# A change to a kernel

A Trainium2 kernel in raw Bass. Each change is traced through the code before it is run; then its result is given, and at the end why.

## The inputs

From the reference program:

~~~python
D_MODEL = 1024
BATCH = 1
SEQ = 256
DEPTH = 2
DEC_BATCH = 1
DEC_SEQ = 256
PAST_LEN = 128
RET_HEADS = 4
RET_HEAD_DIM = 128
RET_WIDTH = RET_HEADS * RET_HEAD_DIM
DIFF_HEADS = 4
DIFF_HEAD_DIM = 64
DIFF_V_DIM = 2 * DIFF_HEAD_DIM
DIFF_WIDTH = DIFF_HEADS * DIFF_V_DIM
MIX_WIDTH = RET_WIDTH + DIFF_WIDTH
IN_COLS = 4 * RET_WIDTH + 3 * DIFF_WIDTH
D_FF = 2816
CHUNK = 128
Q_BLOCK = 128
REL_BUCKETS = 32
REL_MAX_DIST = 128
ROPE_BASE = 10000.0
EPS = 1e-6
kernel_name = "hybrid_retention_diffattn_macaron_encoder"
_drawn_inputs = setup_inputs
def setup_inputs(seed: int = 0) -> dict:
    key = jax.random.key(seed)
    ks = jax.random.split(key, 24)
    f32 = jnp.float32
    nrm = lambda k, s, sc: jax.random.normal(k, s, f32) * sc
    gain = lambda k, s: 1.0 + 0.02 * jax.random.normal(k, s, f32)
    gamma = 1.0 - 2.0 ** (-5.0 - np.arange(RET_HEADS, dtype=np.float32))
    base_logit = jnp.asarray(np.log(gamma / (1.0 - gamma)), f32)
    decay_logit = jnp.broadcast_to(base_logit, (DEPTH, 2, RET_HEADS)) + 0.01 * jax.random.normal(ks[8], (DEPTH, 2, RET_HEADS), f32)
    return {
        "x_prompt": jax.random.normal(ks[0], (BATCH, SEQ, D_MODEL), f32),
        "x_sample": jax.random.normal(ks[1], (DEC_BATCH, DEC_SEQ, D_MODEL), f32),
        "ffn1_norm": gain(ks[2], (DEPTH, D_MODEL)),
        "ffn1_wg": nrm(ks[3], (DEPTH, D_MODEL, D_FF), D_MODEL ** -0.5),
        "ffn1_wu": nrm(ks[4], (DEPTH, D_MODEL, D_FF), D_MODEL ** -0.5),
        "ffn1_wd": nrm(ks[5], (DEPTH, D_FF, D_MODEL), D_FF ** -0.5),
        "mix_norm": gain(ks[6], (DEPTH, D_MODEL)),
        "w_in": nrm(ks[7], (DEPTH, D_MODEL, IN_COLS), D_MODEL ** -0.5),
        "ret_decay_logit": decay_logit,
        "ret_gn_g": gain(ks[9], (DEPTH, RET_WIDTH)),
        "diff_qn_g": gain(ks[10], (DEPTH, 2, DIFF_HEAD_DIM)),
        "diff_kn_g": gain(ks[11], (DEPTH, 2, DIFF_HEAD_DIM)),
        "diff_lambda": nrm(ks[12], (DEPTH, 4, DIFF_HEAD_DIM), 0.1),
        "diff_subln_g": gain(ks[13], (DEPTH, DIFF_V_DIM)),
        "rel_bias_table": nrm(ks[14], (REL_BUCKETS, DIFF_HEADS), 0.1),
        "w_out": nrm(ks[15], (DEPTH, MIX_WIDTH, D_MODEL), MIX_WIDTH ** -0.5),
        "ffn2_norm": gain(ks[16], (DEPTH, D_MODEL)),
        "ffn2_wg": nrm(ks[17], (DEPTH, D_MODEL, D_FF), D_MODEL ** -0.5),
        "ffn2_wu": nrm(ks[18], (DEPTH, D_MODEL, D_FF), D_MODEL ** -0.5),
        "ffn2_wd": nrm(ks[19], (DEPTH, D_FF, D_MODEL), D_FF ** -0.5),
        "final_norm": gain(ks[20], (DEPTH, D_MODEL)),
    }
def setup_inputs(seed=0):
    import zlib
    import numpy as np
    out = dict(_drawn_inputs(seed))
    spreads = {}
    factors = {'ffn1_norm': 3.123,
     'ret_gn_g': 5.029,
     'diff_qn_g': 4.049,
     'diff_kn_g': 4.202,
     'diff_subln_g': 3.411,
     'ffn2_norm': 5.377}
    for name, (base, spread) in spreads.items():
        noise = np.random.default_rng([zlib.crc32(name.encode()), seed]).standard_normal(out[name].shape)
        drawn = base * np.exp(spread * noise) if base else spread * noise
        out[name] = __import__('jax').numpy.asarray(drawn.astype(out[name].dtype))
    for name, factor in factors.items():
        out[name] = (out[name] * factor).astype(out[name].dtype)
    return out
~~~

## The kernel

This version passes the check below. Parts that the changes do not touch are left out, as marked.

~~~python
import math
from contextlib import ExitStack
import numpy as np
import concourse.bass as bass
from concourse import mybir
F32 = mybir.dt.float32
F32R = mybir.dt.float32r
ALU = mybir.AluOpType
ACT = mybir.ActivationFunctionType
AX = mybir.AxisListType
P = 128
DEPTH = 2
SEQ = 256
BATCHES = 2
T = SEQ * BATCHES
D_MODEL = 1024
KD = D_MODEL // P
# ... lines 18 to 20 left out
HEADS = 4
# ... lines 22 to 53 left out
RAW_AT, TILES_OF = {}, []
# ... lines 55 to 85 left out
SOFTS = 3
# ... lines 87 to 118 left out
STATS = 1 + 8 + HEADS + HEADS + 1 + 1
# ... lines 120 to 126 left out
def build(nc, x, w_gu, w_dn, w_p, w_o, par, lam_vec, table, one_hot, cossin, rel, ident_in, centre_in, y):
    with ExitStack() as ctx:
        def sb(name, shape, dt=F32):
            return ctx.enter_context(nc.sbuf_tensor(name, shape, dt))
# ... lines 131 to 142 left out
        acc = sb("acc", [P, T])
        rms = sb("rms", [P, T])
        cs = sb("cs", [P, 2, T])
# ... lines 146 to 148 left out
        o_d = sb("o_d", [P, T])
        o_r = sb("o_r", [P, T])
        ident = sb("ident", [P, P])
        centre = sb("centre", [P, P])
        ones = sb("ones", [P, P])
        blocks = sb("blocks", [P, P])
        ones_r = sb("ones_r", [P, P], F32R)
# ... lines 156 to 159 left out
        next_gain = sb("next_gain", [P, KD])
        neg_max = sb("neg_max", [P, SOFTS, 2 * QT])
# ... lines 162 to 167 stand in the diff
            raw_x = sb_ffn("raw_x", [P, RAW * UT * P])
            w_hi_x = sb_ffn("w_hi_x", [P, 2, UT, P], F32R)
# ... lines 170 to 172 left out
            up = sb_ffn("up", [P, T])
# ... lines 174 to 176 left out
        s1 = sb("s1", [P, 2, T])
        s2 = sb("s2", [P, 2, T])
        s3 = sb("s3", [P, 2, T])
        s4 = sb("s4", [P, 2, T])
        dkq = sb("dkq", [P, 2, 2, T])
        rkq = sb("rkq", [P, 2, 2, T])
        diff_kq = [dkq[:, 0], dkq[:, 1], rkq[:, 1], dkq[:, 0]]
        v = sb("v", [P, T // P, HEADS, P])
        rg = sb("rg", [P, HEADS, T])
        sq = sb("sq", [P, 2, T])
        sub_f = sb("sub_f", [P, T])
# ... lines 188 to 190 left out
        acc_next = o_d
        pool_h = [a_t[:, :, :].rearrange("p a b -> p (a b)"), o_r[:, :]]
        values = acc
# ... lines 194 to 196 left out
        banks = [bank(f"bank{i}", [P, T]) for i in range(2)]
        pair = bank("pair", [P, 2, T])
        banks += [pair[:, 0, :], pair[:, 1, :]] + [bank(f"bank{i}", [P, T]) for i in range(4, 8)]
# ... lines 200 to 202 left out
        prod = {1: banks[0][:, 0:SEQ], 2: banks[1][:, 0:SEQ], 6: banks[1][:, SEQ:T], 5: banks[4][:, 0:SEQ],
                7: banks[4][:, SEQ:T], 3: banks[5][:, 0:SEQ], 4: banks[5][:, SEQ:T]}
        proj = [banks[0], banks[1], banks[5]] + [banks[(t - 1) % 2] for t in range(3, PROJ_TILES)]
        out_banks = [banks[i] for i in (1, 0, 4, 5, 2, 3, 4, 5)]
        turned, o_diff, stat, o_ret = banks[4], banks[5], banks[6], banks[7]
# ... lines 208 to 213 stand in the diff
        line_dram = nc.dram_tensor("bias_lines", (HEADS, P, LINE), F32, kind="Internal").ap()
        per_layer = {}
        def signal(name, count):
            handle = sem(name)
            per_layer[id(handle)] = count
            return handle
        def at(signal_, l, n):
            count = per_layer[id(signal_)]
            return l * count + n if count else n
# ... lines 223 to 231 left out
        consts_r = signal("consts_r", 0)
# ... lines 233 to 240 left out
        rms_copied = signal("rms_copied", 0)
        pool_scaled = signal("pool_scaled", 0)
# ... lines 243 to 251 stand in the diff
        next_log = signal("next_log", 1)
        next_factor = signal("next_factor", 1)
        stat_done = signal("stat_done", STATS)
        stat_free = signal("stat_free", STATS)
        rms_ready = signal("rms_ready", 4)
# ... lines 257 to 333 left out
        def raw_block(c, i, which, half):
            source = raw_x if place(c, i) % 2 == 0 else raw
# ... lines 336 to 365 left out
        def stat_index(which, i=0):
            order = [("mix", 0)]
            for t in range(STEPS):
                if 1 <= t <= PROJ_TILES and TILES[t - 1][0] in ("dk", "dq"):
                    order.append(("qk", 2 * TILES[t - 1][1] + (TILES[t - 1][0] == "dq")))
                if (hd := at_step(subln_at, HEADS, t)) is not None:
                    order.append(("sub", hd))
                if (hd := at_step(ret_var_at, HEADS, t)) is not None:
                    order.append(("ret", hd))
            order += [("ffn2", 0), ("final", 0)]
            assert len(order) == STATS
            return order.index((which, i))
# ... lines 378 to 442 left out
        def _(pool):
# ... lines 444 to 455 left out
            def lo(l, e):
                pool.wait_ge(hi_done, at(hi_done, l, e + 1))
                hi, lo_ = w_tiles(simple_slot(e), TILES_OF[e])
                source = raw_tiles(RAW_AT["e", e], TILES_OF[e])
# ... lines 460 to 464 left out
            def lo_gate(l, f, c, i):
# ... lines 466 to 468 left out
                pool.tensor_tensor(columns(lo_), raw_tiles(RAW_AT["t", m, 0], UT), columns(hi).bitcast(F32),
                                   ALU.subtract).then_inc(g_lo, 1)
            def differences(l, f, c, i):
# ... lines 472 to 476 left out
                pool.tensor_tensor(b11, b12, b11, ALU.subtract).then_inc(t1_done, 1)
                pool.wait_ge(t1_done, at(t1_done, l, m + 1))
                pool.tensor_tensor(b12, b22, b12, ALU.subtract).then_inc(t13_done, 1)
            def lo_differences(l, f, c, i):
# ... lines 481 to 484 left out
                pool.tensor_tensor(columns(lo_).rearrange("p (a b) -> p a b", a=2), both,
                                   columns(hi).rearrange("p (a b) -> p a b", a=2).bitcast(F32),
                                   ALU.subtract).then_inc(t13_lo, 1)
            def lo_b22(l, f, c, i):
# ... lines 489 to 491 left out
                pool.tensor_tensor(columns(lo_), raw_block(c, i, 1, 1), columns(hi).bitcast(F32),
                                   ALU.subtract).then_inc(b22_lo, 1)
# ... lines 494 to 522 left out
            def lo_square(l, which, i):
                squares, hi, lo_, n = split_square(which, i)
                pool.wait_ge(sq_hi, at(sq_hi, l, n + 1))
                pool.tensor_tensor(lo_, squares, hi.bitcast(F32), ALU.subtract).then_inc(sq_lo, 1)
# ... lines 527 to 545 left out
            for k in POOL_SCALED:
                pool.wait_ge(gained, at(gained, 0, k + 1))
                pool.wait_ge(rms_copied, at(rms_copied, 0, 1))
                pool.tensor_tensor(h[:, k, :], pool_h[k], rms[:, :], ALU.mult).then_inc(pool_scaled, 1)
        @block.tensor
        def _(pe):
# ... lines 552 to 559 left out
            def bias_lines():
                pe.wait_ge(table_in, at(table_in, 0, 16 * 2))
                pe.matmul(o_ret[0:HEADS, :], table_rows, one_hot_rows, start=True, stop=True).then_inc(lines_done, 1)
# ... lines 563 to 638 left out
            def product(out, s, m_hi, m_lo, tiles, before=None):
                for k in range(tiles):
                    if before:
# ... lines 642 to 651 stand in the diff
                pe.wait_ge(stat_free, at(stat_free, l, stat_index(which, i)))
                pe.matmul(stat, weights[:, :], hi, start=True, stop=False)
# ... lines 654 to 674 stand in the diff
                    pe.wait_ge(lo_done, at(lo_done, l, E_FFN[f] + s + 1))
                    if f == 1:
# ... lines 677 to 752 left out
            def attention(l):
                pe.wait_ge(const_in, at(const_in, 0, 16 * 2))
                pe.wait_ge(consts_r, at(consts_r, 0, 2))
                for t in range(STEPS):
# ... lines 757 to 764 stand in the diff
                        if t >= 3:
                            pe.wait_ge(proj_free, at(proj_free, l, t - 2 if t < 5 else t - 1))
# ... lines 767 to 821 left out
                    if (hd_n := at_step(ret_scores_at, HEADS, t)) is not None:
                        pe.wait_ge(rot_ready, at(rot_ready, l, 2 * hd_n + 2))
                        pe.wait_ge(pair_free, at(pair_free, l, PAIRS.index(("r", hd_n))))
# ... lines 825 to 835 left out
                    if (hd_n := at_step(ret_mixv_at, HEADS, t)) is not None:
                        pe.wait_ge(pair_free, at(pair_free, l, PAIRS.index(("r", hd_n)) + 1))
                        pe.wait_ge(value_free, at(value_free, l, VALUES.index(("rv", hd_n)) + 1))
# ... lines 839 to 872 left out
            for l in range(DEPTH):
                ffn(l, 0)
# ... lines 875 to 885 stand in the diff
                return ap.rearrange("p a b -> p (a b)")
            def raw_wait(l, key):
                act.wait_ge(raw_in[RAW_AT[key]], at(raw_in[RAW_AT[key]], l, 16 * (RAW_NTH[key] + 1)))
            def split(l, e):
                if e >= UNITS:
                    l, e = l + 1, e - UNITS
                if l == DEPTH:
# ... lines 893 to 895 left out
                act.activation(columns(hi), raw_tiles(RAW_AT["e", e], TILES_OF[e]), ACT.Copy).then_inc(hi_done, 1)
            def slot_free(l, f, c, i, part, product):
# ... lines 898 to 901 left out
                elif c:
                    act.wait_ge(out_done, at(out_done, l, down_output(f, c - 1, SLOT_AFTER_DOWN[s]) + 1))
                elif s in CLASSIC_SLOT:
                    act.wait_ge(gu_done, at(gu_done, l, 2 * CLASSIC * f + CLASSIC_SLOT.index(s) + 1))
            def hi_gate(l, f, c, i):
# ... lines 907 to 909 left out
                act.activation(columns(w_tiles(FAST_SLOTS[place(c, i) % 2][0])[0]), raw_tiles(RAW_AT["t", m, 0], UT),
                               ACT.Copy).then_inc(g_hi, 1)
            def hi_differences(l, f, c, i):
# ... lines 913 to 917 left out
                act.activation(hi, both, ACT.Copy).then_inc(t13_hi, 1)
            def hi_b22(l, f, c, i):
# ... lines 920 to 923 left out
                act.activation(columns(hi), raw_block(c, i, 1, 1), ACT.Copy).then_inc(b22_hi, 1)
            def copy_t1(l, f, c, i):
# ... lines 926 to 931 left out
                act.activation(t_sum, raw_block(c, i, 0, 0), ACT.Copy).then_inc(t1_copied, 1)
            def hi_t2(l, f, c, i):
# ... lines 934 to 936 left out
                act.activation(columns(w_tiles(FAST_SLOTS[place(c, i) % 2][2], KH)[0]), t_sum, ACT.Copy).then_inc(x_hi, 1)
            def hi_t4(l, f, c, i):
# ... lines 939 to 941 left out
                act.activation(columns(w_tiles(FAST_SLOTS[place(c, i) % 2][2], KH)[0]), t_sum, ACT.Copy).then_inc(x_hi, 1)
            def copy_p1(l, f, c, i):
# ... lines 944 to 947 left out
                act.activation(p1_copy[:, :], prod[1], ACT.Copy).then_inc(p1_copied, 1)
# ... lines 949 to 951 left out
            def hi_gated(l, f, c, i):
                act.wait_ge(act_ready, at(act_ready, l, tile_of(f, c, i) + 1))
                act.activation(a_hi[:, i, :], gated, ACT.Copy).then_inc(a_hi_done, 1)
            def mix_terms(l, f, r):
# ... lines 956 to 959 left out
                else:
                    act.wait_ge(acc_next_done, at(acc_next_done, l, KD if l else KD - 2))
# ... lines 962 to 964 left out
            def mix_high(l, f, r):
                for half in range(2):
# ... lines 967 to 969 left out
                    act.activation(mixture(r)[0][:, 2 * half:2 * half + 2, :],
                                   mix_sum[half].rearrange("p (a b) -> p a b", a=2), ACT.Copy).then_inc(mix_hi_done, 1)
            def factor(l, index, out, scale, done):
                act.wait_ge(stat_done, at(stat_done, l, index + 1))
                ins = act.activation(out, stat, ACT.Ln, bias=eps[:, 0:1], scale=scale)
                ins.then_inc(stat_free, 1)
                act.wait_ge(stat_free, at(stat_free, l, index + 1))
                act.activation(out, out, ACT.Exp, scale=-0.5).then_inc(done, 1)
            def last_factor():
                l, index = DEPTH - 1, stat_index("final")
                act.wait_ge(stat_done, at(stat_done, l, index + 1))
                act.activation(rms[:, :], stat, ACT.Ln, bias=eps[:, 0:1]).then_inc(stat_free, 1)
                act.wait_ge(stat_free, at(stat_free, l, index + 1))
                act.activation(stat, rms[:, :], ACT.Exp, scale=-0.5).then_inc(rms_ready, 1)
                act.activation(rms[:, :], rms[:, :], ACT.Exp, scale=-0.5).then_inc(rms_copied, 1)
            def par_at(name, k):
                return pr[:, PAR[name].start + k:PAR[name].start + k + 1]
            def hi_square(l, which, i, done):
# ... lines 988 to 993 stand in the diff
                square(l, norm, k)
# ... lines 995 to 1001 stand in the diff
                square(l, 2, k)
                if l == DEPTH - 1:
                    if k in POOL_SCALED:
                        act.activation(pool_h[k], h[:, k, :], ACT.Copy, scale=fin_gain[:, k:k + 1]).then_inc(gained, 1)
                    return
                act.activation(hg_hi[:, k, :], h[:, k, :], ACT.Copy, scale=next_gain[:, k:k + 1])\
                    .then_inc(hg_hi_done, 1)
                if k >= 2:
                    act.wait_ge(acc_next_done, at(acc_next_done, l, KD + k - 1))
                act.activation(next_sq[k % 2], h[:, k, :], ACT.Square, scale=par_at("final_g", k))\
                    .then_inc(sq_next_done, 1)
            def bias_step(step):
# ... lines 1014 to 1016 left out
                elif step == 1:
# ... lines 1018 to 1020 left out
                else:
                    act.wait_ge(bias_in, at(bias_in, 0, 32))
                    skew = bass.AP(line_dram.tensor, line_dram.offset + P - 1,
                                   [[LINE - 1, P], [P * LINE, HEADS], [1, WIN]])
# ... lines 1025 to 1031 stand in the diff
                if first:
                    hi_gate(l, f, 0, CLASSIC)
# ... lines 1034 to 1037 left out
                if first:
                    act.wait_ge(lines_done, at(lines_done, 0, 1))
                    act.activation(lines, o_ret[0:HEADS, :], ACT.Copy).then_inc(lines_ready, 1)
# ... lines 1041 to 1046 left out
                if first:
                    hi_t2(l, f, 0, CLASSIC)
# ... lines 1049 to 1054 stand in the diff
                    silu(l, f, 0, 0)
                    hi_t2(l, f, 0, CLASSIC)
# ... lines 1057 to 1069 left out
            def opening_factor(l, f):
                if f:
                    factor(l, stat_index("ffn2"), rms[:, :], 1.0, rms_ready)
# ... lines 1073 to 1075 left out
                else:
                    act.wait_ge(next_stat_done, at(next_stat_done, 0, 1))
                act.activation(acc[:, :], stat, ACT.Ln, bias=eps[:, 0:1]).then_inc(next_log, 1)
                act.wait_ge(next_log, at(next_log, l, 1))
                if l:
                    act.activation(stat, acc[:, :], ACT.Exp, scale=-0.5).then_inc(next_factor, 1)
                else:
                    act.activation(acc[:, :], acc[:, :], ACT.Exp, scale=-0.5).then_inc(rms_ready, 1)
# ... lines 1084 to 1148 left out
            def next_chunk(l, f, c, k):
# ... lines 1150 to 1152 left out
                elif k == 6:
                    copy_t1(l, f, c, 0)
                    hi_b22(l, f, c, 0)
                elif k == 7:
                    hi_t2(l, f, c, 0)
                    hi_gate(l, f, c, 1)
            def layer_functions(l, part):
# ... lines 1160 to 1164 left out
                elif part == 2:
                    for i in range(HEADS):
# ... lines 1167 to 1172 stand in the diff
                    if t < PROJ_TILES:
                        act.wait_ge(proj_done, at(proj_done, l, t + 1))
# ... lines 1175 to 1186 left out
                    if kind in ("dk", "dq"):
                        i = 2 * hd + (kind == "dq")
                        factor(l, stat_index("qk", i), s2[:, i % 2, :], 1.0, qk_rms)
                    if (n := at_step(turn_at, N_ITEMS, t)) is not None:
# ... lines 1191 to 1193 left out
                        act.activation(flat(a_t[:, :, :]), turned, ACT.Copy).then_inc(turn_free, 1)
                    if kind in ("dv", "rv"):
                        act.wait_ge(value_done, at(value_done, l, VALUES.index((kind, hd)) + 1))
                        act.activation(v[:, :, hd, :], o_ret.rearrange("p (a b) -> p a b", b=P), ACT.Copy)\
                            .then_inc(value_free, 1)
                    if (n := at_step(mixv_at, N_ITEMS, t)) is not None and n % 2:
                        hd_n = n // 2
                        act.wait_ge(mixv_done, at(mixv_done, l, n + 1))
                        if hd_n:
                            act.wait_ge(mix_ready, at(mix_ready, l, MIX_ORDER.index(("d", hd_n - 1)) + 1))
                        act.wait_ge(sq_lo, at(sq_lo, l, SQUARES.index(("sub", hd_n))))
                        act.activation(s3[:, 1, :], o_diff, ACT.Square).then_inc(o_d_sq, 1)
                        act.activation(o_d[:, :], o_diff, ACT.Copy).then_inc(o_d_ready, 1)
# ... lines 1207 to 1218 left out
                    if (hd_n := at_step(ret_mixv_at, HEADS, t)) is not None:
                        act.wait_ge(ret_mixv, at(ret_mixv, l, hd_n + 1))
                        act.wait_ge(sq_lo, at(sq_lo, l, SQUARES.index(("ret", hd_n))))
# ... lines 1222 to 1228 left out
            for k in range(KD):
                act.wait_ge(x_in[k], at(x_in[k], 0, 16))
                act.activation(hg_hi[:, k, :], h[:, k, :], ACT.Copy, scale=par_at("next_ffn1_g", k))\
# ... lines 1232 to 1235 left out
            for k in range(KD):
                if k == 2:
                    split(0, 2)
                if k >= 4:
                    act.wait_ge(acc_next_done, at(acc_next_done, 0, k - 3))
                act.activation(first_sq[k % 4], h[:, k, :], ACT.Square).then_inc(sq_next_done, 1)
            act.wait_ge(consts, at(consts, 0, 6))
            for l in range(DEPTH):
                ffn(l, 0)
                attention(l)
                for k in range(KD):
                    if k >= 4:
                        prepare(l, 1, k, "ffn2_g", len(CHUNKS) * KD)
                    act.wait_ge(out_done, at(out_done, l, len(CHUNKS) * KD + k + 1))
                    split(l, E_OUT + AHEAD + k)
# ... lines 1251 to 1258 stand in the diff
            steps = [0]
            def norm(f):
                return rms[:, :] if f else acc[:, :]
# ... lines 1262 to 1266 left out
            def lo_part(l, norm, k, gain):
                dve.wait_ge(hg_hi_done, at(hg_hi_done, l, norm * KD + k + 1))
                dve.scalar_tensor_tensor(out=hg_lo[:, k, :], in0=h[:, k, :], scalar=gain,
                                         in1=hg_hi[:, k, :].bitcast(F32), op0=ALU.mult, op1=ALU.subtract)\
                    .then_inc(hg_ready, 1)
            def add_square(l, norm, k):
                dve.wait_ge(sq_done, at(sq_done, l, norm * KD + k + 1))
                if k == 0:
# ... lines 1275 to 1288 stand in the diff
                dve.scalar_tensor_tensor(out=h[:, k, :], in0=product, scalar=half, in1=h[:, k, :], op0=ALU.mult,
                                         op1=ALU.add).then_inc(h_ready, 1)
            def scale_h(l, k):
                dve.scalar_tensor_tensor(out=h[:, k, :], in0=h[:, k, :], scalar=fin_gain[:, k:k + 1], in1=rms[:, :],
                                         op0=ALU.mult, op1=ALU.mult).then_inc(scaled, 1)
            def mix_sums(l, f, r):
                for k in range(KH):
                    if r < 2:
                        dve.wait_ge(mix_term, at(mix_term, l, 2 * KH * f + KH * r + 2 * (k // 2) + 2))
                    elif k == 0:
                        dve.wait_ge(mix_lo_done, at(mix_lo_done, l, 8 * f + 2 * r))
                    total = mix_sum[k // 2][:, (k % 2) * SEQ:(k % 2 + 1) * SEQ]
                    rows = slice(SEQ, T) if r == 1 else slice(0, SEQ)
                    kt = KH + k if r == 3 else k
                    dve.scalar_tensor_tensor(out=total, in0=h[:, kt, rows], scalar=hg_gain(l, f, kt), in1=total,
                                             op0=ALU.mult, op1=ALU.add if r in (1, 3) else ALU.subtract)\
                        .then_inc(mix_sum_done, 1)
            def mix_low(l, f, r):
                for half in range(2):
# ... lines 1308 to 1310 left out
                    dve.tensor_tensor(lo_[:, part, :], mix_sum[half].rearrange("p (a b) -> p a b", a=2),
                                      hi[:, part, :].bitcast(F32), ALU.subtract).then_inc(mix_lo_done, 1)
            def classic_gate(l, f, i):
# ... lines 1314 to 1316 left out
                dve.tensor_tensor(gated, gate_up[i][0], norm(f), ALU.mult).then_inc(gate_ready, 1)
            def classic_up(l, f, i):
                dve.wait_ge(gu_done, at(gu_done, l, 2 * CLASSIC * f + 2 * i + 2))
                dve.tensor_tensor(up[:, :], gate_up[i][1], norm(f), ALU.mult).then_inc(up_ready, 1)
            def classic_mult(l, f, i):
                dve.wait_ge(up_ready, at(up_ready, l, CLASSIC * f + i + 1))
                dve.wait_ge(silu_done, at(silu_done, l, tile_of(f, 0, i) + 1))
                dve.tensor_tensor(gated, gated, up[:, :], ALU.mult).then_inc(act_ready, 1)
            def lo_gated(l, f, c, i):
                dve.wait_ge(a_hi_done, at(a_hi_done, l, tile_of(f, c, i) + 1))
                dve.tensor_tensor(a_lo[:, i, :], gated, a_hi[:, i, :].bitcast(F32), ALU.subtract).then_inc(a_ready, 1)
            def columns(ap):
                return ap.rearrange("p a b -> p (a b)")
            def sum_t2(l, f, c, i):
                m = fast_index(f, c, i)
                dve.wait_ge(t1_copied, at(t1_copied, l, m + 1))
                dve.tensor_tensor(t_sum, t_sum, raw_block(c, i, 1, 1), ALU.subtract).then_inc(t2_done, 1)
            def sum_t4(l, f, c, i):
                m = fast_index(f, c, i)
                dve.wait_ge(x_lo, at(x_lo, l, 2 * m + 1))
                dve.tensor_tensor(t_sum, t_sum, raw_block(c, i, 0, 1), ALU.add).then_inc(t4_done, 1)
            def lo_t(l, f, c, i, which):
                m = fast_index(f, c, i)
                dve.wait_ge(x_hi, at(x_hi, l, 2 * m + which + 1))
                hi, lo_ = w_tiles(FAST_SLOTS[place(c, i) % 2][2], KH)
                dve.tensor_tensor(columns(lo_), t_sum, columns(hi).bitcast(F32), ALU.subtract).then_inc(x_lo, 1)
            def sum_c11(l, f, c, i):
# ... lines 1344 to 1347 left out
                dve.tensor_tensor(gated[:, 0:SEQ], prod[2], p1_copy[:, :], ALU.add).then_inc(c11_done, 1)
            def sum_u2(l, f, c, i):
# ... lines 1350 to 1352 left out
                dve.tensor_tensor(u2[:, :], prod[6], p1_copy[:, :], ALU.add).then_inc(u2_done, 1)
# ... lines 1354 to 1363 left out
            def sum_c22(l, f, c, i):
                m = fast_index(f, c, i)
                dve.wait_ge(u43_done, at(u43_done, l, m + 1))
                dve.tensor_tensor(up[:, SEQ:T], prod[5], u43[:, 1, :], ALU.add).then_inc(c22_done, 1)
            def sum_c21(l, f, c, i):
                m = fast_index(f, c, i)
                dve.wait_ge(p_done[3], at(p_done[3], l, m + 1))
                dve.tensor_tensor(gated[:, SEQ:T], prod[4], u43[:, 1, :], ALU.add).then_inc(c21_done, 1)
            def sum_c12(l, f, c, i):
                dve.tensor_tensor(up[:, 0:SEQ], prod[3], u43[:, 0, :], ALU.add).then_inc(c12_done, 1)
            def fast_gate(l, f, c, i):
# ... lines 1375 to 1377 left out
                dve.tensor_tensor(gated, gated, norm(f), ALU.mult).then_inc(gate_ready, 1)
            def fast_mult(l, f, c, i):
# ... lines 1380 to 1383 left out
                dve.tensor_tensor(gated, gated, up[:, :], ALU.mult).then_inc(unscaled, 1)
                dve.wait_ge(unscaled, at(unscaled, l, m + 1))
# ... lines 1386 to 1392 stand in the diff
                mix_sums(l, f, 2)
# ... lines 1394 to 1399 left out
                dve.wait_ge(rms_ready, at(rms_ready, l, 2 * f + 1))
# ... lines 1401 to 1418 left out
                lo_t(l, f, 0, CLASSIC + 1, 0)
# ... lines 1420 to 1425 stand in the diff
                dve.tensor_tensor(stat, stat, rms[:, :], ALU.mult).then_inc(next_mean, 1)
            def opening_norm(l):
                dve.wait_ge(next_factor, at(next_factor, l - 1, 1))
                dve.tensor_tensor(acc[:, :], stat, rms[:, :], ALU.mult).then_inc(rms_ready, 1)
# ... lines 1430 to 1449 left out
            def ffn(l, f):
                opening_tiles(l, f)
                for c, n in enumerate(CHUNKS):
# ... lines 1453 to 1457 left out
                    for k in range(KD):
# ... lines 1459 to 1462 left out
                        if c < len(CHUNKS) - 1:
                            if f == 0 and c == 1 and k in FUNCTIONS_AFTER:
                                layer_functions(l, FUNCTIONS_AFTER.index(k))
# ... lines 1466 to 1469 left out
                        elif f == 0:
# ... lines 1471 to 1477 stand in the diff
                            lo_part(l, 3, k, next_gain[:, k:k + 1])
                            add_next_square(l, KD, k, next_sq)
            def layer_functions(l, part):
                logit = pr[:, PAR["decay"]]
                neg, mag, z, s_, p_, q_, t_, log_gamma = (lg[:, i, :] for i in range(8))
                if part == 0:
# ... lines 1484 to 1498 left out
                    dve.tensor_reduce(lam[:, 0:2], prod, AX.X, ALU.add).then_inc(log_exp, 1)
# ... lines 1500 to 1504 left out
                elif part == 1:
                    dve.wait_ge(log_done, at(log_done, l, 1))
                    dve.tensor_scalar(s_, z, 2.0, None, ALU.add).then_inc(dve_step, 1)
# ... lines 1508 to 1525 left out
                    dve.scalar_tensor_tensor(out=log_gamma, in0=t_, scalar=-2.0, in1=neg, op0=ALU.mult,
                                             op1=ALU.subtract).then_inc(dve_step, 1)
                    dve.wait_ge(dve_step, next_step(l))
                elif part == 2:
                    for i in range(HEADS):
# ... lines 1531 to 1533 left out
                        dve.scalar_tensor_tensor(out=decay[:, i, :], in0=o_d[:, 0:WIN], scalar=log_gamma[:, i:i + 1],
                                                 in1=decay[:, i, :], op0=ALU.mult, op1=ALU.add).then_inc(decay_arg, 1)
                else:
# ... lines 1537 to 1542 left out
                    dve.scalar_tensor_tensor(out=NEG_LAM, in0=lam[:, 1:2], scalar=par_at("lam_init"), in1=lam[:, 0:1],
                                             op0=ALU.subtract, op1=ALU.subtract).then_inc(dve_step, 1)
                    next_step(l)
            def mixed(l, which, source):
                k = MIX_ORDER.index(which)
                dve.tensor_copy(a_hi[:, k, :], source).then_inc(dve_step, 1)
                dve.wait_ge(dve_step, next_step(l))
# ... lines 1550 to 1555 stand in the diff
                    if t < PROJ_TILES:
                        take_over(l, t)
                    if t == 1:
                        for i in range(2):
                            dve.tensor_tensor(cs[:, i, :], cs[:, i, :], rms[:, :], ALU.mult).then_inc(dve_step, 1)
# ... lines 1561 to 1567 left out
                    if (n := at_step(turn_at, N_ITEMS, t + 1)) is not None:
                        dve.wait_ge(exp_done, at(exp_done, l, n + 1))
                        weights, sums = soft[n % SOFTS], den[:, n % SOFTS, :]
                        dve.reciprocal(sums, sums).then_inc(dve_step, 1)
                        dve.wait_ge(dve_step, next_step(l))
                        for j in range(QT):
                            ins = dve.tensor_scalar(weights[:, 1, j, :], weights[:, 1, j, :],
# ... lines 1575 to 1582 left out
                    if (n := at_step(scores_at, N_ITEMS, t)) is not None:
# ... lines 1584 to 1587 left out
                        dve.tensor_tensor(soft[n % SOFTS], pair[:, :, :].rearrange("p a (j k) -> p a j k", j=QT),
                                          windows(bias, n // 2), ALU.add).then_inc(pair_free, 1)
# ... lines 1590 to 1599 left out
                    if (hd_n := at_step(ret_scores_at, HEADS, t)) is not None:
                        dve.wait_ge(pair_done, at(pair_done, l, PAIRS.index(("r", hd_n)) + 1))
# ... lines 1602 to 1605 left out
                    if (hd_n := at_step(ret_var_at, HEADS, t)) is not None:
                        if hd_n:
                            dve.wait_ge(mix_ready, at(mix_ready, l, MIX_ORDER.index(("r", hd_n - 1)) + 1))
# ... lines 1609 to 1617 left out
            def take_over(l, t):
                kind, hd = TILES[t]
                source = proj[t]
                dve.wait_ge(proj_done, at(proj_done, l, t + 1))
                if kind in ("rk", "rq"):
# ... lines 1623 to 1629 left out
                    dve.tensor_tensor(cross[HALF:P], source[0:HALF], cs[0:HALF, 1, :], ALU.mult).then_inc(proj_free, 1)
                    dve.wait_ge(proj_free, at(proj_free, l, t + 1))
                    dve.tensor_tensor(dst, dst, cross, ALU.add).then_inc(rot_ready, 1)
                    return
                if kind in ("dk", "dq"):
                    if hd == 3:
                        dve.wait_ge(pair_done, at(pair_done, l, PAIRS.index(("d", 1)) + 1))
                    dst = diff_kq[hd][:, int(kind == "dq"), :]
                elif kind == "rg":
                    dst = rg[:, hd, :]
                else:
                    if use := VALUES.index((kind, hd)):
                        dve.wait_ge(value_done, at(value_done, l, use))
                    dst = values[:, :]
                dve.tensor_tensor(dst, source, rms[:, :], ALU.mult).then_inc(proj_free, 1)
# ... lines 1645 to 1649 left out
            for l in range(DEPTH):
# ... lines 1651 to 1653 left out
                for k in range(KD):
                    add_output(l, len(CHUNKS) * KD + k, k, out_banks[k], 1.0)
# ... lines 1656 to 1663 stand in the diff
                                             op0=ALU.mult, op1=ALU.mult).then_inc(scaled, 1)
def bucket_of(rel):
# ... lines 1666 to 1671 left out
def kernel(**inputs):
    import concourse.bacc as bacc
# ... lines 1674 to 1677 left out
    x = x.T.reshape(KD, P, T).transpose(1, 0, 2)
# ... lines 1679 to 1681 left out
    w_gu = np.empty((DEPTH, 2, NF, 2, P, UT, P), f32)
    w_dn = np.zeros((DEPTH, 2, len(CHUNKS), KD, P, UT, P), f32)
    for f in range(2):
        for which, name in enumerate(("wg", "wu")):
# ... lines 1686 to 1714 left out
    ang = (np.arange(T) % SEQ).astype(f32)[None, :] * inv[:, None]
# ... lines 1716 to 1719 left out
    arrays = {
        "x": x, "w_gu": w_gu.reshape(-1, P, UT * P), "w_dn": w_dn.reshape(-1, P, UT * P),
        "w_p": w_p.reshape(-1, P, UT * P), "w_o": w_o.reshape(-1, P, UT * P), "par": par, "lam_vec": lam_vec,
        "table": a["rel_bias_table"], "one_hot": one_hot, "cossin": cossin, "rel": rel, "ident": np.eye(P, dtype=f32),
# ... lines 1724 to 1730 stand in the diff
    result = run_bass_kernel_spmd(nc, [arrays], core_ids=[0]).results[0]["out_y"]
    out = result.transpose(2, 1, 0).reshape(BATCHES, 1, SEQ, D_MODEL)
    return out[0], out[1]
~~~

## The check

Each version is built for the chip and then run in the instruction-level simulator with its race detector on. The run must end, and the outputs must be finite and agree with the reference within bounds. A version can fail by a data race, a semaphore race, a deadlock, NaN or inf, wrong values, a read of memory that it has not written, or a refusal by the build. The simulator fills memory that was never written with NaN and refuses most reads of bytes that still belong to an earlier tile.

## Change 1, to the kernel above

~~~diff
--- before.py
+++ after.py
@@ -162,6 +162,8 @@
         den = sb("den", [P, SOFTS, 2 * QT])
         lg = sb("lg", [P, 8, 2 * HEADS])
         lam = sb("lam", [P, 6])
+        norm_hi = sb("norm_hi", [P, 2, T], F32R)
+        norm_lo = sb("norm_lo", [P, 2, T], F32R)
         with ExitStack() as ffn_only:
             def sb_ffn(name, shape, dt=F32):
                 return ffn_only.enter_context(nc.sbuf_tensor(name, shape, dt))
@@ -208,6 +210,7 @@
         gated, t_sum = banks[6], banks[7]
         norm_sq = [banks[6], banks[7]]
         next_sq = [banks[4], banks[5]]
+        norm_total, next_total = norm_sq[(KD - 1) % 2], next_sq[(KD - 1) % 2]
         first_sq = [banks[4], banks[5], banks[7], banks[3]]
         mix_sum = [banks[4], banks[5]]
         row_dram = nc.dram_tensor("bias_rows", (HEADS, LINE), F32, kind="Internal").ap()
@@ -243,9 +246,11 @@
         hg_hi_done = signal("hg_hi_done", 3 * KD)
         hg_ready = signal("hg_ready", 3 * KD)
         sq_done = signal("sq_done", 3 * KD)
-        acc_done = signal("acc_done", 3 * KD - 1)
+        acc_done = signal("acc_done", 3 * KD)
         sq_next_done = signal("sq_next_done", KD)
         acc_next_done = signal("acc_next_done", KD)
+        norm_hi_done = signal("norm_hi_done", 4)
+        norm_lo_done = signal("norm_lo_done", 4)
         next_stat_done = signal("next_stat_done", 1)
         half_mean = signal("half_mean", 1)
         next_mean = signal("next_mean", 1)
@@ -642,10 +647,15 @@
                         before(k)
                     last = three(out, (s, k), m_hi[:, k, :], m_lo[:, k, :], k == 0, k == tiles - 1)
                 return last
-            def statistic(l, weights, source, index):
-                if index:
-                    pe.wait_ge(stat_free, at(stat_free, l, index))
-                pe.matmul(stat, weights[:, :], source, start=True, stop=True).then_inc(stat_done, 1)
+            def norm_matmuls(l, n, buffer):
+                pe.wait_ge(norm_lo_done, at(norm_lo_done, l, n + 1))
+                pe.matmul(stat, ones_r[:, :], norm_hi[:, buffer, :], start=True, stop=False)
+                return pe.matmul(stat, ones_r[:, :], norm_lo[:, buffer, :], start=False, stop=True)
+            def norm_split_statistic(l, which, n):
+                pe.wait_ge(consts_r, at(consts_r, 0, 1))
+                if stat_index(which):
+                    pe.wait_ge(stat_free, at(stat_free, l, stat_index(which)))
+                norm_matmuls(l, n, 0).then_inc(stat_done, 1)
             def split_statistic(l, weights, which, i):
                 _, hi, lo, n = split_square(which, i)
                 pe.wait_ge(sq_lo, at(sq_lo, l, n + 1))
@@ -654,21 +664,22 @@
                 pe.matmul(stat, weights[:, :], lo, start=False, stop=True).then_inc(stat_done, 1)
             def classic_tiles(l, f):
                 def norm_statistic():
-                    if f == 0:
+                    if l + f == 0:
                         pe.wait_ge(acc_next_done, at(acc_next_done, l, KD))
-                        if l:
-                            pe.wait_ge(stat_free, at(stat_free, l - 1, STATS))
                         pe.matmul(stat, ones[:, :], acc_next[:, :], start=True, stop=True).then_inc(next_stat_done, 1)
-                        if l == 0:
-                            bias_lines()
+                        bias_lines()
+                    elif f == 0:
+                        norm_split_statistic(l - 1, "final", 3)
                     else:
-                        pe.wait_ge(acc_done, at(acc_done, l, 2 * KD))
-                        statistic(l, ones, acc[:, :], stat_index("ffn2"))
+                        norm_split_statistic(l, "ffn2", 2)
                 late = l + f == 0
                 if late:
                     first_units()
                 else:
                     first_two(l, gate_up[0], E_FFN[f], 2 * f, gu_done, norm_statistic)
+                    if f == 0:
+                        pe.wait_ge(stat_free, at(stat_free, l - 1, STATS))
+                        norm_matmuls(l, 0, 1).then_inc(next_stat_done, 1)
                 for s in range(2, 4):
                     if late and s == 3:
                         norm_statistic()
@@ -757,8 +768,7 @@
                     if t == 0:
                         first_two(l, proj, E_ATT, 1, proj_done)
                     elif t == 1:
-                        pe.wait_ge(acc_done, at(acc_done, l, KD))
-                        statistic(l, ones, acc[:, :], stat_index("mix"))
+                        norm_split_statistic(l, "mix", 1)
                     elif t < PROJ_TILES:
                         s = t % SLOTS
                         pe.wait_ge(lo_done, at(lo_done, l, E_ATT + t + 1))
@@ -875,11 +885,11 @@
                 attention(l)
                 finish_out(l)
                 ffn(l, 1)
-                pe.wait_ge(acc_done, at(acc_done, l, 3 * KD - 1))
-                pe.wait_ge(stat_free, at(stat_free, l, stat_index("final")))
-                pe.matmul(stat, ones[:, :], acc[:, :], start=True, stop=False)
-                pe.wait_ge(sq_done, at(sq_done, l, 3 * KD))
-                pe.matmul(stat, ones[:, :], up[:, :], start=False, stop=True).then_inc(stat_done, 1)
+            pe.wait_ge(acc_done, at(acc_done, l, 3 * KD - 1))
+            pe.wait_ge(stat_free, at(stat_free, l, stat_index("final")))
+            pe.matmul(stat, ones[:, :], acc[:, :], start=True, stop=False)
+            pe.wait_ge(sq_done, at(sq_done, l, 3 * KD))
+            pe.matmul(stat, ones[:, :], up[:, :], start=False, stop=True).then_inc(stat_done, 1)
         @block.scalar
         def _(act):
             def columns(ap):
@@ -988,6 +998,13 @@
                 squares, hi, _, n = split_square(which, i)
                 act.wait_ge(done, at(done, l, i + 1))
                 act.activation(hi, squares, ACT.Copy).then_inc(sq_hi, 1)
+            def norm_high(l, n):
+                if n:
+                    act.wait_ge(acc_done, at(acc_done, l, n * KD))
+                else:
+                    act.wait_ge(acc_next_done, at(acc_next_done, l, KD))
+                source = norm_total if n else next_total
+                act.activation(norm_hi[:, 0 if n else 1, :], source, ACT.Copy).then_inc(norm_hi_done, 1)
             def prepare(l, norm, k, gain, h_count):
                 act.wait_ge(h_ready, at(h_ready, l, h_count + k + 1))
                 act.activation(hg_hi[:, k, :], h[:, k, :], ACT.Copy, scale=par_at(gain, k)).then_inc(hg_hi_done, 1)
@@ -995,7 +1012,7 @@
             def square(l, norm, k):
                 if k >= 2:
                     act.wait_ge(acc_done, at(acc_done, l, norm * KD + k - 1))
-                out = up[:, :] if norm == 2 and k == KD - 1 else norm_sq[k % 2]
+                out = up[:, :] if (l, norm, k) == (DEPTH - 1, 2, KD - 1) else norm_sq[k % 2]
                 act.activation(out, h[:, k, :], ACT.Square).then_inc(sq_done, 1)
             def prepare_next(l, k, h_count):
                 act.wait_ge(h_ready, at(h_ready, l, h_count + k + 1))
@@ -1025,7 +1042,12 @@
                     act.dma_start(bias[:, :, :], skew).then_inc(bias_in, 16)
             def opening_tiles(l, f):
                 first = l + f == 0
+                if l and f == 0:
+                    norm_high(l - 1, 3)
+                    norm_high(l, 0)
                 mix_terms(l, f, 0)
+                if f:
+                    norm_high(l, 2)
                 if first:
                     split(0, 3)
                 mix_high(l, f, 0)
@@ -1049,6 +1071,8 @@
                     act.preload_act_table_set("silu_and_others")
                     silu(l, f, 0, 0)
                 else:
+                    if f == 0:
+                        factor(l - 1, stat_index("final"), rms[:, :], 1.0, rms_ready)
                     opening_factor(l, f)
                     act.preload_act_table_set("silu_and_others")
                     copy_t1(l, f, 0, CLASSIC)
@@ -1167,6 +1191,7 @@
                         act.wait_ge(decay_arg, at(decay_arg, l, i + 1))
                         act.activation(decay[:, i, :], decay[:, i, :], ACT.Exp).then_inc(decay_exp, 1)
             def attention(l):
+                norm_high(l, 1)
                 factor(l, stat_index("mix"), rms[:, :], 1.0, rms_ready)
                 for t in range(STEPS):
                     kind, hd = TILES[t] if t < PROJ_TILES else (None, 0)
@@ -1251,8 +1276,6 @@
                     if k < 4:
                         prepare(l, 1, k, "ffn2_g", len(CHUNKS) * KD)
                 ffn(l, 1)
-                if l < DEPTH - 1:
-                    factor(l, stat_index("final"), rms[:, :], 1.0, rms_ready)
             last_factor()
         @block.vector
         def _(dve):
@@ -1275,14 +1298,21 @@
                     dve.tensor_copy(acc[:, :], norm_sq[0]).then_inc(acc_done, 1)
                 else:
                     dve.wait_ge(acc_done, at(acc_done, l, norm * KD + k))
-                    dve.tensor_tensor(acc[:, :], norm_sq[k % 2], acc[:, :], ALU.add).then_inc(acc_done, 1)
+                    total = norm_total if k == KD - 1 else acc[:, :]
+                    dve.tensor_tensor(total, norm_sq[k % 2], acc[:, :], ALU.add).then_inc(acc_done, 1)
+            def norm_low(l, n):
+                dve.wait_ge(norm_hi_done, at(norm_hi_done, l, n + 1))
+                source, i = (norm_total, 0) if n else (next_total, 1)
+                dve.tensor_tensor(norm_lo[:, i, :], source, norm_hi[:, i, :].bitcast(F32), ALU.subtract)\
+                    .then_inc(norm_lo_done, 1)
             def add_next_square(l, start, k, squares):
                 dve.wait_ge(sq_next_done, at(sq_next_done, l, start + k + 1))
                 if k == 0:
                     dve.tensor_copy(acc_next[:, :], squares[0]).then_inc(acc_next_done, 1)
                 else:
                     dve.wait_ge(acc_next_done, at(acc_next_done, l, start + k))
-                    dve.tensor_tensor(acc_next[:, :], squares[k % len(squares)], acc_next[:, :], ALU.add)\
+                    total = next_total if start and k == KD - 1 else acc_next[:, :]
+                    dve.tensor_tensor(total, squares[k % len(squares)], acc_next[:, :], ALU.add)\
                         .then_inc(acc_next_done, 1)
             def add_output(l, count, k, product, half):
                 dve.wait_ge(out_done, at(out_done, l, count + 1))
@@ -1386,7 +1416,12 @@
                 dve.tensor_tensor(gated, gated, norm(f), ALU.mult).then_inc(act_ready, 1)
             def opening_tiles(l, f):
                 first = l + f == 0
+                if l and f == 0:
+                    norm_low(l - 1, 3)
+                    norm_low(l, 0)
                 mix_sums(l, f, 0)
+                if f:
+                    norm_low(l, 2)
                 mix_low(l, f, 0)
                 mix_sums(l, f, 1)
                 mix_low(l, f, 1)
@@ -1420,6 +1455,7 @@
                 lo_gated(l, f, 0, 1)
                 sum_t4(l, f, 0, CLASSIC + 1)
             def opening_mean(l):
+                dve.wait_ge(rms_ready, at(rms_ready, l - 1, 4))
                 dve.wait_ge(next_stat_done, at(next_stat_done, l, 1))
                 dve.tensor_tensor(stat, stat, rms[:, :], ALU.mult).then_inc(half_mean, 1)
                 dve.wait_ge(half_mean, at(half_mean, l - 1, 1))
@@ -1471,7 +1507,7 @@
                             lo_part(l, 1, k, par_at("mix_g", k))
                             add_square(l, 0, k)
                         else:
-                            if k < KD - 1:
+                            if l < DEPTH - 1 or k < KD - 1:
                                 add_square(l, 2, k)
                             if l == DEPTH - 1:
                                 continue
@@ -1550,6 +1586,7 @@
                 dve.tensor_tensor(a_lo[:, k, :], source, a_hi[:, k, :].bitcast(F32), ALU.subtract)\
                     .then_inc(mix_ready, 1)
             def attention(l):
+                norm_low(l, 1)
                 dve.wait_ge(rms_ready, at(rms_ready, l, 2))
                 dve.wait_ge(bias_in, at(bias_in, 0, 48))
                 for t in range(STEPS):
@@ -1656,8 +1693,8 @@
                     lo_part(l, 2, k, par_at("ffn2_g", k))
                     add_square(l, 1, k)
                 ffn(l, 1)
-                dve.wait_ge(rms_ready, at(rms_ready, l, 4))
                 assert steps[0] == DVE_STEPS, steps[0]
+            dve.wait_ge(rms_ready, at(rms_ready, DEPTH - 1, 4))
             for k in range(KD):
                 if k not in POOL_SCALED:
                     dve.scalar_tensor_tensor(out=h[:, k, :], in0=h[:, k, :], scalar=fin_gain[:, k:k + 1], in1=stat,
@@ -1724,7 +1761,7 @@
         "centre": np.eye(P, dtype=f32) - f32(1.0 / P),
     }
     arrays = {"in_" + k: np.ascontiguousarray(v_, f32) for k, v_ in arrays.items()}
-    nc = bacc.Bacc("TRN2", target_bir_lowering=False, num_devices=1)
+    nc = bacc.Bacc("TRN2", target_bir_lowering=False, num_devices=1, dynamic_dma_scratch_size=1024)
     args = [nc.dram_tensor(k, v_.shape, F32, kind="ExternalInput").ap() for k, v_ in arrays.items()]
     y = nc.dram_tensor("out_y", (P, KD, T), F32, kind="ExternalOutput").ap()
     build(nc, *args, y)
~~~

### Trace

1. Hunks in order.
 - SBUF: `norm_hi`, `norm_lo`, each `[P, 2, T]` F32R, 4,096 B per partition, 8,192 B together.
 - PSUM aliases: `norm_total = norm_sq[1] = banks[7]`, `next_total = next_sq[1] = banks[5]`, since `(KD - 1) % 2` is 1.
 - Semaphores: `acc_done` 23 to 24 per layer; new `norm_hi_done` and `norm_lo_done`, 4 per layer.
 - PE: `statistic` gives way to `norm_matmuls` and `norm_split_statistic`; the classic-tiles statistic, attention's `t == 1` and the final statistic change.
 - ACT: `norm_high`; `square` keeps `up` for the last layer only; calls in `opening_tiles` and `attention`; `factor(l - 1, "final")` moves into the opening.
 - DVE: `norm_low`; last sums go to `norm_total` and `next_total`; calls in `opening_tiles` and `attention`; `opening_mean` gains a wait; the `rms_ready` 4 wait leaves the layer loop.
 - Host: `dynamic_dma_scratch_size=1024`.

2. Space. Growth is 8 KiB a partition, and the scratch is set to 1024. The Trainium skill on SBUF gives a 16 KiB DMA carveout, so the change presumably frees more than it takes. The full total cannot be formed because allocations are left out.

3. Operand legality. `norm_high` is an ACT copy from PSUM to an F32R SBUF tile. `norm_low` has one PSUM input, `source`, and one SBUF input, `norm_hi[...].bitcast(F32)`, so the limit of one PSUM tensor input to VectorE holds. The matmuls take `ones_r` F32R with F32R moving tiles of 512 columns, one bank. `total = norm_total` at k = 7 has in0 `norm_sq[1]`, the same bank 7, and in1 `acc` in SBUF: an in-place write, element for element. The same holds for `next_total` with `squares[1]` in bank 5. Legal.

4. `acc_done` counts. Layer 0 makes 24 increments: norm 0, 1, 2 with k = 0..7. Norm 2 at k = 7 now runs because `l < DEPTH - 1`. `norm_high(0, 3)` waits for 24, which is reached. Layer 1 stops at k = 6 for norm 2, total 47; PE waits for `at(acc_done, 1, 23)` = 24 + 23 = 47. Reached. For layer 1 the last square goes to `up` and PE adds it through `sq_done` 48. Consistent.

5. `norm_hi_done` values. Layer 0 calls n = 1, 2, 3, never n = 0: `norm_high(l, 0)` stands under `if l and f == 0`. So layer 0 makes 3 increments, while `norm_low(0, 1)` waits for `at(norm_hi_done, 0, 2)` = 2.
 Could that hang? The first ACT call of layer 0 is n = 1 and raises the semaphore to 1; the next, n = 2, follows on ACT in `opening_tiles(0, 1)`, after all of `attention(0)`. ACT's `attention` begins with `norm_high(l, 1)` and then `factor(l, stat_index("mix"), ...)`, which waits for `stat_done`. PE produces that only after `norm_lo_done` 2 in `norm_split_statistic(l, "mix", 1)`. DVE's `norm_low(0, 1)` waits for `norm_hi_done` 2. Only a starting value or an unseen increment in layer 0 could supply the missing one.

6. Are there other increments? `signal(name, count)` records a count and takes `sem(name)`; nothing printed increments it. All added increments are in `norm_high` and `norm_low`, and these names are new, so the unchanged left-out lines cannot use them. The only question is `at`: `return l * count + n if count else n`. With l = 0, count = 4, n = 2 it gives 2. Calls on ACT before `attention(0)`: `opening_tiles(0, 0)` has `l` = 0, so `if l and f == 0` is false, and `if f` is false. No call. So the value is 1 when DVE waits for 2.

7. The wait cycle, followed through. ACT: `norm_high(0, 1)` finishes, `norm_hi_done` = 1. ACT then stands at `act.wait_ge(stat_done, at(stat_done, 0, 1))`, since `stat_index("mix")` is 0. PE at t = 0 runs `first_two`, and at t = 1 waits for `norm_lo_done` >= 2; its value is 0. DVE stands at the first line of its `attention`, `norm_low(0, 1)`, waiting for `norm_hi_done` >= 2. Each of the three queues is blocked, and the next increment of `norm_hi_done` lies behind ACT's blocked wait. No path leads out, on any schedule, provided the wait value has no hidden offset.

8. Test of a hidden offset. Other signals whose layer-0 share is short show how the file treats them. `next_log` has count 1: layer 0's opening factor increments it through `act.activation(acc[:, :], stat, ACT.Ln, ...)` in the shared path. `next_factor` has count 1 and is incremented only if `l`; its waiter uses `at(next_factor, l - 1, 1)`, which shifts the index for exactly this reason. `half_mean` likewise uses `at(half_mean, l - 1, 1)`. `norm_low` uses plain `l` with `n + 1` and gets no such shift. The count of 4 with n = 0 first is therefore one ahead of the increments throughout layer 0: n = 1, 2, 3 yield 1, 2, 3 against waits 2, 3, 4. No line closes this.

9. Remaining places: bank 5 at layer 1's opening. ACT runs `norm_high(l, 0)` and then `mix_terms(l, f, 0)`, whose seen wait is `acc_next_done` at KD. `mix_sum[1]` is `banks[5]`, the same bank as `next_total`. DVE's `norm_low(l, 0)` reads `next_total` after ACT's copy. No printed ACT wait names `norm_lo_done`, so the write of the third term is apparently unordered with that read; the writing lines 962 to 964 are left out. This would be a race, but it lies in layer 1.

10. Bank 7 in `opening_tiles(l, 1)`: `norm_low(l, 2)` reads `norm_total` before `mix_low(l, f, 0)` on DVE. The later overwrite by `copy_t1` comes on ACT after further mixture steps. Some of its waits are left out. It also lies after the block of step 7.

11. Buffer 0 of `norm_hi` between n = 1, 2, 3: each `factor` waits for `stat_done`, which PE raises after reading the tiles, so the next `norm_high` follows the read. This closes. `opening_mean` waits for `at(rms_ready, l - 1, 4)`, which matches the moved factor. This closes too.

12. Weighing. The blocked wait of step 7 is met first, in layer 0's attention, and does not depend on timing: DVE needs 2 where only 1 increment can have happened. The bank 5 race of step 9 belongs to layer 1, which the run does not reach. The forecast is a deadlock, with a data race as the lesser alternative should the check report on unordered accesses ahead of the stop.

Verdict before the run: it deadlocks (chance of passing: 3 in 100).

### Result

The version deadlocked.

~~~text
DeadlockException: Deadlock detected!
simulate(): machine quiescent with 55 timeline(s) still parked — deadlock:
  core 0 I-1265: parked on SemWait { wait: SyncWait { sync_type: semaphore, id: 104, ant_name: Some("hi_done"), wait_mode: sem_ge_imm, wait_value: Some(33), wait_reg: None }, receive_overhead_ns: 35 }
  core 0 I-16221: parked on SemWait { wait: SyncWait { sync_type: semaphore, id: 143, ant_name: Some("stat_done"), wait_mode: sem_ge_imm, wait_value: Some(1), wait_reg: None }, receive_overhead_ns: 8 }
[cut]
~~~

## Trying a fix

Steps 5 to 8 found it. `stat_done` 1 is ACT's `factor` of step 7; `hi_done` 33's queue is unnamed and the message is cut. Waits need `n`, not `n + 1`, on both new semaphores. Step 9's bank 5 overlap needs an ACT wait before `mix_terms`.

~~~diff
--- before.py
+++ after.py
@@ -649,5 +649,5 @@
                 return last
             def norm_matmuls(l, n, buffer):
-                pe.wait_ge(norm_lo_done, at(norm_lo_done, l, n + 1))
+                pe.wait_ge(norm_lo_done, at(norm_lo_done, l, n))
                 pe.matmul(stat, ones_r[:, :], norm_hi[:, buffer, :], start=True, stop=False)
                 return pe.matmul(stat, ones_r[:, :], norm_lo[:, buffer, :], start=False, stop=True)
@@ -1046,4 +1046,5 @@
                     norm_high(l - 1, 3)
                     norm_high(l, 0)
+                    act.wait_ge(norm_lo_done, at(norm_lo_done, l, 0))
                 mix_terms(l, f, 0)
                 if f:
@@ -1302,5 +1303,5 @@
                     dve.tensor_tensor(total, norm_sq[k % 2], acc[:, :], ALU.add).then_inc(acc_done, 1)
             def norm_low(l, n):
-                dve.wait_ge(norm_hi_done, at(norm_hi_done, l, n + 1))
+                dve.wait_ge(norm_hi_done, at(norm_hi_done, l, n))
                 source, i = (norm_total, 0) if n else (next_total, 1)
                 dve.tensor_tensor(norm_lo[:, i, :], source, norm_hi[:, i, :].bitcast(F32), ALU.subtract)\
~~~

The calls run as (0,1), (0,2), (0,3), (1,0), (1,1), (1,2), so `l * 4 + n` gives 1 to 6, exactly the increments made. ACT's new wait for 4 depends only on copies already issued, so it adds no cycle. The main risk is layer 1's opening: PE now waits for `stat_free` before its third tile, and left-out ACT lines ahead of `factor` might need that tile. Chance of passing: 77 in 100.

The patched version passed the check.

The pass confirms that with `n` in place of `n + 1` the waits of both semaphores are met and the values agree (simulator only, not run on a chip). The patch cures the fault and keeps the change. The ACT wait rests partly on left-out lines, was not tested alone, and stands earlier than step 9 needs: only the write to bank 5 has to follow `norm_low(l, 0)`, so the wait could stand inside `mix_terms`, ahead of that write. "Depends only on copies already issued" is false: DVE must also reach `norm_low(l, 0)`.

## Why change 1 failed

The deciding rule comes from the code: a wait never ends if its value can come only from instructions behind another wait that itself depends on it. Before the change PE waited on `acc_done` itself, for example `at(acc_done, l, KD)`, whose counts skip no slot in layer 0, so those waits were met. A chip would hang as well by the same semaphore values (not run).

The trace in hindsight. The forecast was right, and by the real cause: steps 5 to 7 decided it. One remark is false and did not bear on the forecast: step 8 lists `next_log` among the signals short in layer 0, though layer 0 increments it, as that step itself says. Recounted: `acc_done` 24 in layer 0 and 47 at the last wait, tiles of 4,096 B a partition each, layer-0 waits of 2, 3 and 4.

Step 2 rested on a guess about the scratch; the build went through, so space was no bar. Step 9 rested on left-out lines, and the failing run stopped before layer 1, so no run showed its race on bank 5. The patched version orders that place with an ACT wait on `norm_lo_done`, and no run tried it without the wait. Step 10 also leaned on left-out waits.

To carry over. When a semaphore gets a fixed count per layer and some layer skips one of its slots, list the increments in issue order and compare the total reached at each with the wait value its slot number gives.
